# A change to a kernel

A Trainium2 kernel in raw Bass for eight cores. Each change is traced through the code before it is run; then its result is given, and at the end why.

## The inputs

From the reference program:

~~~python
D_MODEL = 2048
BATCH = 8
SEQ = 2048
DEPTH = 1
SSM_WIDTH = D_MODEL // 2
SSM_GROUP = 16
SSM_GROUPS = SSM_WIDTH // SSM_GROUP
SSM_STATE = 64
DT_MIN = 1e-3
DT_MAX = 1e-1
CONV_WIDTH = D_MODEL // 2
CONV_K = 3
D_FF = 5504
EPS = 1e-6
IN_COLS = SSM_WIDTH + 3 * CONV_WIDTH + 2 * D_MODEL
kernel_name = "hybrid_s5_shortconv_macaron_block"
def setup_inputs(seed: int = 0) -> dict:
    key = jax.random.key(seed)
    ks = jax.random.split(key, 32)
    f32 = jnp.float32
    D, F, W, CW, G, N, C = D_MODEL, D_FF, SSM_WIDTH, CONV_WIDTH, SSM_GROUPS, SSM_STATE, SSM_GROUP
    def nrm(k, shape, scale):
        return jax.random.normal(k, shape, f32) * scale
    def gain(k, n):
        return 1.0 + 0.02 * jax.random.normal(k, (n,), f32)
    return {
        "x": jax.random.normal(ks[0], (BATCH, SEQ, D), f32),
        "ffn1_norm": gain(ks[1], D),
        "ffn1_w_gate": nrm(ks[2], (D, F), D ** -0.5),
        "ffn1_w_up": nrm(ks[3], (D, F), D ** -0.5),
        "ffn1_w_down": nrm(ks[4], (F, D), F ** -0.5),
        "mix_norm": gain(ks[5], D),
        "w_in": nrm(ks[6], (D, IN_COLS), D ** -0.5),
        "ssm_lambda_re": -0.5 + 0.01 * jax.random.normal(ks[7], (G, N), f32),
        "ssm_lambda_im": math.pi * jnp.broadcast_to(jnp.arange(N, dtype=f32), (G, N))
                         + 0.01 * jax.random.normal(ks[8], (G, N), f32),
        "ssm_log_dt": jax.random.uniform(ks[9], (G,), f32, math.log(DT_MIN), math.log(DT_MAX)),
        "ssm_b_re": nrm(ks[10], (G, N, C), (2 * C) ** -0.5),
        "ssm_b_im": nrm(ks[11], (G, N, C), (2 * C) ** -0.5),
        "ssm_c_re": nrm(ks[12], (G, C, N), N ** -0.5),
        "ssm_c_im": nrm(ks[13], (G, C, N), N ** -0.5),
        "ssm_d": nrm(ks[14], (W,), 1.0),
        "ssm_w_glu": nrm(ks[15], (W, W), W ** -0.5),
        "ssm_b_glu": nrm(ks[16], (W,), 0.01),
        "ssm_w_out": nrm(ks[17], (W, D), W ** -0.5),
        "conv_w": nrm(ks[18], (CONV_K, CW), CONV_K ** -0.5),
        "conv_b": nrm(ks[19], (CW,), 0.01),
        "conv_w_out": nrm(ks[20], (CW, D), CW ** -0.5),
        "w_o": nrm(ks[21], (D, D), D ** -0.5),
        "ffn2_norm": gain(ks[22], D),
        "ffn2_w_gate": nrm(ks[23], (D, F), D ** -0.5),
        "ffn2_w_up": nrm(ks[24], (D, F), D ** -0.5),
        "ffn2_w_down": nrm(ks[25], (F, D), F ** -0.5),
        "final_norm": gain(ks[26], D),
    }
~~~

## The kernel

This version passes the check below. Parts that the changes do not touch are left out, as marked.

~~~python
import numpy as np
import concourse.bass as bass
import concourse.mybir as mybir
from concourse.bass_utils import run_bass_kernel_spmd
F32 = mybir.dt.float32
BF16 = mybir.dt.bfloat16
AF = mybir.ActivationFunctionType
ALU = mybir.AluOpType
D = 2048
S = 2048
FF = 5504
NF = FF // 128
CH = 1024
NCH = S // CH
NT = CH // 128
L = 8
NM = CH // L
W = 1024
G = 64
TWO_PI = float(2 * np.pi)
MAGIC = 12582912.0
class T:
# ... lines 23 to 33 left out
    def __init__(self, off, size, tiles):
        self.off = off
        self.size = size
        self.tiles = tiles
        self.dead = False
class Prog:
    ENG = ("pe", "act", "dve", "pool", "sp")
    EPOCH = 30000
# ... lines 42 to 49 left out
    def newsem(self, name):
        h = self.nc.alloc_semaphore(name=name)
        self.sems.append(h)
        return len(self.sems) - 1
    def _engev(self, e):
        if self.esem[e] is None or self.ecnt[e] >= self.EPOCH:
            self.esem[e] = self.newsem(f"s_{e}_{len(self.sems)}")
            self.ecnt[e] = 0
        self.ecnt[e] += 1
        return (self.esem[e], self.ecnt[e])
    def _waits(self, eng, reads, writes):
        evs = {}
        for t in reads:
# ... lines 63 to 74 left out
        for s, v in evs.items():
# ... lines 76 to 79 left out
            seen[s] = v
            waits.append((s, v))
        return waits
    def _commit(self, ev, reads, writes):
# ... lines 84 to 87 left out
        for t in reads:
            if t.r.get(s, 0) < v:
                t.r[s] = v
    def op(self, eng, fn, reads=(), writes=()):
        waits = self._waits(eng, reads, writes)
        ev = self._engev(eng)
        self.q[eng].append((waits, fn, (ev[0], 1)))
        self._commit(ev, reads, writes)
        return ev
    def dma(self, eng, fn, reads=(), writes=(), sem_tile=None):
        waits = self._waits(eng, reads, writes)
        st = sem_tile if sem_tile is not None else (writes[0] if writes else reads[0])
        if st.name not in self.dsems:
            self.dsems[st.name] = [self.newsem(f"d_{st.name}"), 0]
        rec = self.dsems[st.name]
        rec[1] += 16
        ev = (rec[0], rec[1])
        self.q[eng].append((waits, fn, (rec[0], 16)))
        self._commit(ev, reads, writes)
        return ev
    def wait_all(self, eng, evs):
        waits = []
        seen = self.seen[eng]
        for s, v in evs:
            if seen.get(s, 0) >= v:
                continue
            seen[s] = v
            waits.append((s, v))
        self.q[eng].append((waits, None, None))
    def emit(self):
        sems = self.sems
        with self.nc.Block() as block:
            def mk(e):
                def body(eng):
                    for waits, fn, inc in self.q[e]:
                        for s, v in waits:
                            eng.wait_ge(sems[s], v)
                        if fn is not None:
                            ins = fn(eng)
# ... lines 127 to 134 left out
C_G1, C_GM, C_G2, C_CW, C_CB, C_SD, C_BG, C_SC2PI = 0, 16, 32, 48, 72, 80, 88, 96
WT = 2048
NB = 16
SWB = 4 * 192 + 4 * 128 + 4 * 256
TBM = NM + 1
def build():
    nc = bass.Bass("TRN2", target_bir_lowering=False)
    P = Prog(nc)
    def din(name, shape, dt=F32):
        return nc.dram_tensor(name, list(shape), dt, kind="ExternalInput").ap()
    def dscr(name, shape, dt):
        return nc.dram_tensor(name, list(shape), dt, kind="Internal").ap()
# ... lines 147 to 163 left out
    iota_d = din("iota", [128, TBM])
    out = nc.dram_tensor("out", [S, D], F32, kind="ExternalOutput").ap()
# ... lines 166 to 171 left out
    x_t = x.rearrange("(c m j) d -> c j m d", c=NCH, j=L)
    out_t = out.rearrange("(c m j) d -> c j m d", c=NCH, j=L)
    Thd = [[T(None, f"hd{i}_{j}") for j in range(4)] for i in range(2 * NT)]
    T_I = [T(None, f"swI{q}") for q in range(8)]
    T_O = [T(None, f"swO{q}") for q in range(8)]
    T_Tp = T(None, "swT")
    T_TAB = [T(None, f"tabd{b}") for b in range(NB)]
# ... lines 179 to 181 left out
    SBB = (nc.sbuf_base + 63) // 64 * 64
    SBE = nc.sbuf_usable_end
    fence = nc.sbuf_tensor("fence", [128, SBE - SBB - 64], mybir.dt.uint8).__enter__()
    handles = {}
    regions = []
    def alloc(name, shape, dt, off, subs=1):
        n = 1
        for s_ in shape[1:]:
            n *= s_
        nbytes = n * (2 if dt == BF16 else 4)
        assert off % 32 == 0 and SBB + off + nbytes <= SBE, (name, off, nbytes)
        key = (name, off, tuple(shape), dt)
        if key not in handles:
            nm = name.rstrip("0123456789_")
            handles[key] = nc.alloc_sbuf_tensor_at(nm, list(shape), dt, offset=SBB + off)
        h = handles[key]
        deps = {}
        keep = []
        for r in regions:
            if r.off < off + nbytes and off < r.off + r.size:
                r.dead = True
                for o in r.tiles:
                    if o.w is not None and deps.get(o.w[0], 0) < o.w[1]:
                        deps[o.w[0]] = o.w[1]
                    for s_, v in o.r.items():
                        if deps.get(s_, 0) < v:
                            deps[s_] = v
                if r.off >= off and r.off + r.size <= off + nbytes:
                    continue
            keep.append(r)
        tiles = [T(h, name if subs == 1 else f"{name}.{i}") for i in range(subs)]
        for t in tiles:
            t.r = dict(deps)
        reg = Region(off, nbytes, tiles)
        for t in tiles:
            t.reg = reg
        keep.append(reg)
        regions[:] = keep
        return tiles[0] if subs == 1 else (h, tiles)
    pb = []
    for i in range(8):
        t = nc.psum_tensor(f"pb{i}", [128, 512], F32).__enter__()
        pb.append(T(t, f"pb{i}"))
    NSLOT = 7
    O_UT = [0, 32768]
    O_RING = 65536
    O_C = O_RING + NSLOT * 4096
    O_VEC, O_IDB, O_CST, O_STAT, O_SM, O_ZC = O_C, O_C + 512, O_C + 768, O_C + 832, O_C + 1088, O_C + 1088 + 7 * 256
    O_A = O_ZC + 64
    assert O_A % 32 == 0
    O_ACT = O_A
    O_SG = O_A + NF * 2048
    O_XQ = O_SG + 4096
    O_HROW = O_XQ + 4096
    O_RES = [O_HROW + 8192 + 2048 * i for i in range(4)] + [O_HROW + 2048 * i for i in range(4)]
    ring = [alloc(f"ring{i}", [128, WT], BF16, O_RING + 4096 * i) for i in range(NSLOT)]
    vec = alloc("vecs", [128, 128], F32, O_VEC)
    identb = alloc("identb", [128, 128], BF16, O_IDB)
    cst = alloc("cst", [128, 4], F32, O_CST)
    stat_h, Tstat = alloc("stat", [128, 64], F32, O_STAT, subs=4)
    sm_h, Tsm = alloc("small", [128, 7, G], F32, O_SM, subs=7)
    I_R, I_INIT, I_LAST, I_COSL, I_SINL, I_T6, I_T7 = range(7)
    zc_h, Tzc = alloc("zcar", [128, 8, 2], F32, O_ZC, subs=8)
    def smv(i):
        return sm_h[:, i, :]
    def col(c):
        return vec.ap[:, c:c + 1]
    class WS:
        def __init__(self):
            self.loads = []
            self.issued = 0
            self.cur = 0
            self.rel = 0
        def add(self, src, n=WT):
            self.loads.append((src, n))
        def pump(self):
            while self.issued < len(self.loads) and self.issued < self.rel + NSLOT:
                src, n = self.loads[self.issued]
                t = ring[self.issued % NSLOT]
                P.dma("pool", lambda e, t=t, src=src, n=n: e.dma_start(out=t.ap[:, 0:n], in_=src, max_dma_last_dim=8192), writes=[t])
                self.issued += 1
        def get(self):
            self.pump()
            t = ring[self.cur % NSLOT]
            assert self.cur < self.issued
            self.cur += 1
            return t
        def done(self, n=1):
            self.rel += n
            self.pump()
    ws = WS()
    DCH = [(k, min(4, NF - k)) for k in range(0, NF, 4)]
# ... lines 274 to 303 left out
    side = []
    def tick(n=1):
        for _ in range(n):
            for g in list(side):
                try:
                    next(g)
                except StopIteration:
                    side.remove(g)
    def drain_side():
        while side:
            tick()
    class Rot:
        def __init__(self, banks):
            self.banks = banks
            self.k = 0
        def next(self):
            b = pb[self.banks[self.k % len(self.banks)]]
            self.k += 1
            return b
    uT = [None, None]
    def new_uT(c):
        uT[c] = alloc(f"uT{c}", [128, 16, CH], BF16, O_UT[c], subs=NT)
    def rstd_ops(k, col0=0):
        st = Tstat[k]
        b = 16 * k
        P.op("act", lambda e: e.activation(out=stat_h[:, b + 1:b + 2], in_=stat_h[:, b:b + 1], func=AF.Sqrt, scale=1.0 / D, bias=cst.ap[:, 0:1]),
             reads=[st, cst], writes=[st])
        P.op("dve", lambda e: e.reciprocal(out=stat_h[:, b + 2:b + 3], in_=stat_h[:, b + 1:b + 2]), reads=[st], writes=[st])
        return stat_h[:, b + 2:b + 3]
    ncnt = [0]
    def hsrc(c, i, src, c0=0, cw=D):
        if src == "x":
            return x_t[c, i][:, c0:c0 + cw], []
        r0 = (c * NT + i) * 128
        return h_d[r0:r0 + 128, c0:c0 + cw], Thd[c * NT + i][c0 // 512:(c0 + cw) // 512]
    def norm_gen(c, src, gcol0, gap=2, first=False):
        new_uT(c)
        uh, ut = uT[c]
        for i in range(NT):
            if first and i % 2:
                hr = alloc("hrowb", [128, D], F32, O_HROW + 8192)
            else:
                hr = alloc("hrow", [128, D], F32, O_HROW)
            ap, rd = hsrc(c, i, src)
            P.dma("sp", lambda e, hr=hr, ap=ap: e.dma_start(out=hr.ap[:], in_=ap), reads=rd, writes=[hr])
            for _ in range(gap):
                yield
            xq = alloc("xqb" if first and i % 2 else "xq", [128, D], BF16, O_SG if first and i % 2 else O_XQ)
            k = ncnt[0] % 4
            ncnt[0] += 1
            st = Tstat[k]
            if first and i % 2 == 0:
                P.op("dve", lambda e, hr=hr, xq=xq, k=k: e.scalar_tensor_tensor(out=xq.ap[:], in0=hr.ap[:], scalar=1.0, in1=hr.ap[:], op0=ALU.mult, op1=ALU.mult,
                                                                               accum_out=stat_h[:, 16 * k:16 * k + 1]),
                     reads=[hr], writes=[xq, st])
            else:
                P.op("act", lambda e, hr=hr, xq=xq, k=k: e.activation(out=xq.ap[:], in_=hr.ap[:], func=AF.Square, accum_out=stat_h[:, 16 * k:16 * k + 1]),
                     reads=[hr], writes=[xq, st])
            rs = rstd_ops(k)
            P.op("act", lambda e, hr=hr, xq=xq, rs=rs: e.activation(out=xq.ap[:], in_=hr.ap[:], func=AF.Copy, scale=rs), reads=[hr, st], writes=[xq])
            for _ in range(gap):
                yield
            for half in range(2):
                bank = pb[6 + half]
                pv = bank.ap[:].bitcast(BF16)
                for q in range(8):
                    kc = half * 8 + q
                    P.op("pe", lambda e, pv=pv, q=q, kc=kc, xq=xq: e.transpose(pv[:, q * 128:(q + 1) * 128], xq.ap[:, kc * 128:(kc + 1) * 128], identb.ap[:]),
                         reads=[xq, identb], writes=[bank])
                g0 = gcol0 + half * 8
                P.op("dve", lambda e, pv=pv, half=half, i=i, g0=g0: e.tensor_tensor(
                        out=uh[:, half * 8:(half + 1) * 8, i * 128:(i + 1) * 128],
                        in0=pv.rearrange("p (k m) -> p k m", k=8),
                        in1=vec.ap[:, g0:g0 + 8].unsqueeze(2).broadcast_to([128, 8, 128]), op=ALU.mult),
                     reads=[bank, vec], writes=[ut[i]])
            if gap:
                yield
    def mm_group(bank, wt, wofs, rhs, n, rd):
        for kc in range(n):
            P.op("pe", lambda e, kc=kc: e.matmul(bank.ap[:], wt.ap[:, wofs + kc * 128:wofs + (kc + 1) * 128], rhs(kc), start=(kc == 0), stop=(kc == n - 1)),
                 reads=[wt] + rd(kc), writes=[bank])
    def u_rhs(c, h):
        uh, ut = uT[c]
        return (lambda kc: uh[:, kc, h * 512:(h + 1) * 512]), (lambda kc: ut[4 * h:4 * h + 4])
    out_evs = []
    def down(c, nf, chunks, lhs, res_src, scale, final=False):
        hfin = []
        if final:
            gf = alloc("gfin", [128, D], F32, O_SG)
            P.dma("sp", lambda e: e.dma_start(out=gf.ap[:], in_=gfin_d), writes=[gf])
            for i in range(NT):
                hfin.append(alloc(f"hfin{i}", [128, D], F32, 8192 * i))
            stf_h, Tstf = alloc("statf", [128, 64], F32, O_STAT, subs=NT)
        for j in range(4):
            res = []
            for i in range(NT):
                t = alloc(f"res{i}", [128, 512], F32, O_RES[i])
                ap, rd = hsrc(c, i, res_src, j * 512, 512)
                P.dma("sp", lambda e, t=t, ap=ap: e.dma_start(out=t.ap[:], in_=ap), reads=rd, writes=[t])
                res.append(t)
            for ck, (f0, n) in enumerate(chunks):
                wt = ws.get()
                for i in range(NT):
                    for q in range(n):
                        f = f0 + q
                        la, lt = lhs(f)
                        P.op("pe", lambda e, i=i, q=q, la=la, f=f, wt=wt: e.matmul(pb[i].ap[:], la[:, i * 128:(i + 1) * 128], wt.ap[:, q * 512:(q + 1) * 512],
                                                                               start=(f == 0), stop=(f == nf - 1)),
                             reads=lt + [wt], writes=[pb[i]])
                    if ck == len(chunks) - 1:
                        t = res[i]
                        if final:
                            hf = hfin[i]
                            dst = hf.ap[:, j * 512:(j + 1) * 512]
                            P.op("dve", lambda e, i=i, t=t, dst=dst: e.scalar_tensor_tensor(out=dst, in0=pb[i].ap[:], scalar=scale, in1=t.ap[:], op0=ALU.mult, op1=ALU.add),
                                 reads=[pb[i], t], writes=[hf])
                            P.op("act", lambda e, dst=dst, t=t, i=i, j=j: e.activation(out=t.ap[:], in_=dst, func=AF.Square, accum_out=stf_h[:, 8 * i + j:8 * i + j + 1]),
                                 reads=[hf], writes=[t, Tstf[i]])
                            if j == 3:
                                b = 8 * i
                                st = Tstf[i]
                                P.op("dve", lambda e, b=b: e.reduce_sum(out=stf_h[:, b + 4:b + 5], in_=stf_h[:, b:b + 4], axis=mybir.AxisListType.X), reads=[st], writes=[st])
                                P.op("act", lambda e, b=b: e.activation(out=stf_h[:, b + 5:b + 6], in_=stf_h[:, b + 4:b + 5], func=AF.Sqrt, scale=1.0 / D, bias=cst.ap[:, 0:1]),
                                     reads=[st, cst], writes=[st])
                                P.op("dve", lambda e, b=b: e.reciprocal(out=stf_h[:, b + 6:b + 7], in_=stf_h[:, b + 5:b + 6]), reads=[st], writes=[st])
                                rs = stf_h[:, b + 6:b + 7]
                                P.op("dve", lambda e, hf=hf, rs=rs: e.scalar_tensor_tensor(out=hf.ap[:], in0=hf.ap[:], scalar=rs, in1=gf.ap[:], op0=ALU.mult, op1=ALU.mult),
                                     reads=[hf, st, gf], writes=[hf])
                                ev = P.dma("sp", lambda e, hf=hf, i=i: e.dma_start(out=out_t[c, i], in_=hf.ap[:]), reads=[hf], sem_tile=hf)
                                out_evs.append(ev)
                        else:
                            P.op("dve", lambda e, i=i, t=t: e.scalar_tensor_tensor(out=t.ap[:], in0=pb[i].ap[:], scalar=scale, in1=t.ap[:], op0=ALU.mult, op1=ALU.add),
                                 reads=[pb[i], t], writes=[t])
                            r0 = (c * NT + i) * 128
                            P.dma("sp", lambda e, t=t, r0=r0, j=j: e.dma_start(out=h_d[r0:r0 + 128, j * 512:(j + 1) * 512], in_=t.ap[:]),
                                  reads=[t], writes=[Thd[c * NT + i][j]], sem_tile=t)
                ws.done()
    def ffn(c, res_src, lead=0, final=False):
        sg = None
        rot = Rot([0, 1, 2, 3])
        act = [None] * NF
        cnt = 0
        seq = [(f, h) for h in range(2) for f in range(lead)] + [(f, h) for f in range(lead, NF) for h in range(2)]
        slots = {}
        left = {}
        for (f, h) in seq:
            if f not in slots:
                slots[f] = (ws.get(), ws.get())
                left[f] = 2
                act[f] = alloc(f"act{f}", [128, CH], BF16, O_ACT + 2048 * f, subs=2)
            rhs, rd = u_rhs(c, h)
            bg, bu = rot.next(), rot.next()
            mm_group(bg, slots[f][0], 0, rhs, 16, rd)
            tick()
            mm_group(bu, slots[f][1], 0, rhs, 16, rd)
            if sg is None and (lead == 0 or f >= lead):
                sg = [alloc(f"sg{i}", [128, 512], F32, O_SG + 2048 * i) for i in range(2)]
            if sg is not None:
                s_ = sg[cnt % 2]
            else:
                s_ = alloc(f"sgx{cnt % 2}", [128, 512], F32, O_ACT + 2048 * (NF - 4 + cnt % 2))
            P.op("act", lambda e, s_=s_, bg=bg: e.activation(out=s_.ap[:], in_=bg.ap[:], func=AF.Silu), reads=[bg], writes=[s_])
            ah, at = act[f]
            P.op("dve", lambda e, s_=s_, bu=bu, ah=ah, h=h: e.tensor_tensor(out=ah[:, h * 512:(h + 1) * 512], in0=bu.ap[:], in1=s_.ap[:], op=ALU.mult),
                 reads=[bu, s_], writes=[at[h]])
            cnt += 1
            left[f] -= 1
            if left[f] == 0:
                ws.done(2)
            tick()
        drain_side()
        down(c, NF, DCH, lambda f: (act[f][0], act[f][1]), res_src, 0.5, final=final)
    def mixer(c):
        o = O_A
        ya_h, Tya = alloc("ya", [128, 8, CH], BF16, o, subs=16)
        yb_h, Tyb = alloc("yb", [128, 8, CH], BF16, o + 16384, subs=16)
        o += 32768
        O_M2 = o
        def bufs(name, shape, dt, n):
            nonlocal o
            sz = 1
            for s_ in shape[1:]:
                sz *= s_
            sz = (sz * (2 if dt == BF16 else 4) + 31) // 32 * 32
# ... lines 488 to 495 left out
        SW = bufs("SW", [128, SWB], BF16, 2)
        TB = bufs("TB", [128, 2, 4, TBM], F32, 2)
        a1 = bufs("a1_", [128, 4, NM], F32, 2)
        a2 = bufs("a2_", [128, 4, NM], F32, 1)
        Z = bufs("Z", [128, 4, TBM], F32, 2)
# ... lines 501 to 528 left out
                        P.dma("sp", lambda e, tb=tb, r0=r0: e.dma_start(out=vb_d[r0:r0 + 128, :], in_=tb.ap[:]), reads=[tb], writes=[T_vb[cb]], sem_tile=tb)
                        P.dma("sp", lambda e, t=t, r0=r0: e.dma_start(out=v_d[r0:r0 + 128, :], in_=t.ap[:]), reads=[t], writes=[T_v[cb]], sem_tile=t)
# ... lines 531 to 611 left out
            P.dma("sp", lambda e: e.dma_start(out=dst, in_=ys.ap[:]), reads=[ys], writes=[T_y[b]], sem_tile=ys)
        def eld(cb):
            r0 = cb * 128
            P.dma("sp", lambda e: e.dma_start(out=v32.ap[:], in_=v_d[r0:r0 + 128, :]), reads=[T_v[cb]], writes=[v32])
            P.dma("sp", lambda e: e.dma_start(out=yre.ap[:], in_=y_d[r0:r0 + 128, :]), reads=[T_y[2 * cb], T_y[2 * cb + 1]], writes=[yre])
# ... lines 617 to 625 left out
        def at(u, fn):
            todo.setdefault(u, []).append(fn)
# ... lines 628 to 654 left out
        def gate(wt, h, q):
            bk = rot2.next()
            rhs, rd = u_rhs(c, h)
            mm_group(bk, wt, 0, rhs, 16, rd)
            t = sab[q][h]
            P.op("act", lambda e: e.activation(out=t.ap[:], in_=bk.ap[:], func=AF.Sigmoid), reads=[bk], writes=[t])
            tick()
# ... lines 662 to 668 left out
        def merge(i, h):
            mh, mt = mg[i]
            sa, sb_ = sab[0][h], sab[1][h]
            P.op("dve", lambda e: e.tensor_tensor(out=mh[:, h * 512:(h + 1) * 512], in0=sa.ap[:], in1=sb_.ap[:], op=ALU.add), reads=[sa, sb_], writes=[mt[h]])
# ... lines 673 to 714 left out
        down(c, 16, [(k, 4) for k in range(0, 16, 4)], lambda f: (mg[f][0], mg[f][1]), "h", 1.0)
    def final_gen(c):
        gf = alloc("gfin", [128, D], F32, O_UT[0])
        P.dma("sp", lambda e: e.dma_start(out=gf.ap[:], in_=gfin_d), writes=[gf])
        for i in range(NT):
# ... lines 720 to 728 left out
            P.op("act", lambda e, hr=hr, xq=xq, k=k: e.activation(out=xq.ap[:], in_=hr.ap[:], func=AF.Square, accum_out=stat_h[:, 16 * k:16 * k + 1]),
                 reads=[hr], writes=[xq, st])
            rs = rstd_ops(k)
            yield
            P.op("dve", lambda e, hr=hr, rs=rs: e.scalar_tensor_tensor(out=hr.ap[:], in0=hr.ap[:], scalar=rs, in1=gf.ap[:], op0=ALU.mult, op1=ALU.mult),
                 reads=[hr, st, gf], writes=[hr])
            ev = P.dma("sp", lambda e, hr=hr, i=i: e.dma_start(out=out_t[c, i], in_=hr.ap[:]), reads=[hr], sem_tile=hr)
            out_evs.append(ev)
            yield
            yield
    def setup_gen():
        O_S = O_UT[1]
        O_H = O_ACT + 26 * 2048
        ho = [O_H]
        def hb(name, shape):
            n = 4
            for s_ in shape[1:]:
                n *= s_
            t = alloc(name, shape, F32, ho[0])
            ho[0] += (n + 31) // 32 * 32
            assert ho[0] <= O_ACT + (NF - 4) * 2048
            return t
        def dve(fn, rd, wr):
            P.op("dve", fn, reads=rd, writes=wr)
        def tt(o, a, b, op, rd, wr):
            P.op("dve", lambda e: e.tensor_tensor(out=o, in0=a, in1=b, op=op), reads=rd, writes=wr)
        def ts(o, a, s1, s2, op0, op1, rd, wr):
            P.op("dve", lambda e: e.tensor_scalar(out=o, in0=a, scalar1=s1, scalar2=s2, op0=op0, op1=op1), reads=rd, writes=wr)
        lam = hb("lam_s", [128, 3, G])
        iota = hb("iota_s", [128, TBM])
        P.dma("sp", lambda e: e.dma_start(out=lam.ap[:], in_=lam_d), writes=[lam])
        P.dma("sp", lambda e: e.dma_start(out=iota.ap[:], in_=iota_d), writes=[iota])
        dve(lambda e: e.memset(smv(I_INIT), 0.0), [], [Tsm[I_INIT]])
        yield
        dt = hb("dt_s", [128, G])
        ld_ = hb("ld_s", [128, G])
        th = hb("th_s", [128, G])
        ph = hb("ph_s", [128, G])
        t0 = hb("t0_s", [128, G])
        t1 = hb("t1_s", [128, G])
        t2 = hb("t2_s", [128, G])
        fre = hb("fre_s", [128, G])
        fim = hb("fim_s", [128, G])
        E9 = hb("E9", [128, 9, G])
        q9 = hb("q9", [128, 2, 9, G])
        P9 = hb("P9", [128, 2, 9, G])
        lre, lim, ldt = lam.ap[:, 0, :], lam.ap[:, 1, :], lam.ap[:, 2, :]
        P.op("act", lambda e: e.activation(out=dt.ap[:], in_=ldt, func=AF.Exp), reads=[lam], writes=[dt])
        ts(lre, lre, -1e-4, None, ALU.min, ALU.bypass, [lam], [lam])
        tt(ld_.ap[:], lre, dt.ap[:], ALU.mult, [lam, dt], [ld_])
        dve(lambda e: e.scalar_tensor_tensor(out=th.ap[:], in0=lim, scalar=1.0 / TWO_PI, in1=dt.ap[:], op0=ALU.mult, op1=ALU.mult), [lam, dt], [th])
        tt(E9.ap[:], ld_.ap[:].unsqueeze(1).broadcast_to([128, 9, G]), iota.ap[:, 0:9].unsqueeze(2).broadcast_to([128, 9, G]), ALU.mult, [ld_, iota], [E9])
        P.op("act", lambda e: e.activation(out=E9.ap[:], in_=E9.ap[:], func=AF.Exp), reads=[E9], writes=[E9])
        P.op("act", lambda e: e.activation(out=smv(I_R), in_=E9.ap[:, 8, :], func=AF.Copy), reads=[E9], writes=[Tsm[I_R]])
        tt(q9.ap[:, 1], th.ap[:].unsqueeze(1).broadcast_to([128, 9, G]), iota.ap[:, 0:9].unsqueeze(2).broadcast_to([128, 9, G]), ALU.mult, [th, iota], [q9])
        ts(q9.ap[:, 0], q9.ap[:, 1], 0.25, None, ALU.add, ALU.bypass, [q9], [q9])
        q9f = q9.ap[:].rearrange("p a b c -> p (a b c)")
# ... lines 786 to 795 left out
        for (dst, add) in ((I_COSL, 0.25), (I_SINL, 0.0)):
# ... lines 797 to 804 left out
        dve(lambda e: e.reciprocal(out=t0.ap[:], in_=t0.ap[:]), [t0], [t0])
        ts(t1.ap[:], are, -1.0, None, ALU.add, ALU.bypass, [P9], [t1])
        tt(fre.ap[:], t1.ap[:], lre, ALU.mult, [t1, lam], [fre])
        tt(t2.ap[:], aim, lim, ALU.mult, [P9, lam], [t2])
        tt(fre.ap[:], fre.ap[:], t2.ap[:], ALU.add, [fre, t2], [fre])
        tt(fre.ap[:], fre.ap[:], t0.ap[:], ALU.mult, [fre, t0], [fre])
        tt(fim.ap[:], aim, lre, ALU.mult, [P9, lam], [fim])
        tt(t2.ap[:], t1.ap[:], lim, ALU.mult, [t1, lam], [t2])
        tt(fim.ap[:], fim.ap[:], t2.ap[:], ALU.subtract, [fim, t2], [fim])
        tt(fim.ap[:], fim.ap[:], t0.ap[:], ALU.mult, [fim, t0], [fim])
        yield
        Q9 = hb("Q9", [128, 4, 9, G])
        fb = [t.ap[:].unsqueeze(1).broadcast_to([128, 9, G]) for t in (fre, fim)]
        tt(Q9.ap[:, 0], P9.ap[:, 0], fb[0], ALU.mult, [P9, fre], [Q9])
        tt(Q9.ap[:, 2], P9.ap[:, 1], fb[1], ALU.mult, [P9, fim], [Q9])
        tt(Q9.ap[:, 0], Q9.ap[:, 0], Q9.ap[:, 2], ALU.subtract, [Q9], [Q9])
        tt(Q9.ap[:, 1], P9.ap[:, 0], fb[1], ALU.mult, [P9, fim], [Q9])
        tt(Q9.ap[:, 2], P9.ap[:, 1], fb[0], ALU.mult, [P9, fre], [Q9])
        tt(Q9.ap[:, 1], Q9.ap[:, 1], Q9.ap[:, 2], ALU.add, [Q9], [Q9])
        ts(Q9.ap[:, 2:4], Q9.ap[:, 0:2], -1.0, None, ALU.mult, ALU.bypass, [Q9], [Q9])
        yield
        lo, hi = slice(0, 64), slice(64, 128)
        so = [O_S]
        def sb_(name, shape, dt_=F32):
            n = 4 if dt_ == F32 else 2
            for s_ in shape[1:]:
                n *= s_
            t = alloc(name, shape, dt_, so[0])
            so[0] += (n + 31) // 32 * 32
            assert so[0] <= O_S + 32768, name
            return t
        def cp(dst, src, rd, wr):
            P.op("dve", lambda e: e.tensor_copy(out=dst, in_=src), reads=rd, writes=wr)
        CK = sb_("CK", [128, G, 16])
# ... lines 839 to 856 left out
        Osb = sb_("Osb", [128, 4, 2, 16, 8], BF16)
        tmp2 = sb_("stmp2", [128, 4, 16, 8])
        for b in range(NB):
            gs = slice(4 * b, 4 * b + 4)
            for v in range(2):
                def cf(k):
                    return coef[k].ap[:, 1:9, gs].rearrange("p e g -> p g e").unsqueeze(2).broadcast_to([128, 4, 16, 8])
                def cc(k):
                    return Ct.ap[:, gs, k, :].unsqueeze(3).broadcast_to([128, 4, 16, 8])
                tt(tmp1.ap[:], cc(0), cf(2 * v), ALU.mult, [Ct, coef[2 * v]], [tmp1])
                tt(tmp2.ap[:], cc(1), cf(2 * v + 1), ALU.mult, [Ct, coef[2 * v + 1]], [tmp2])
                tt(Osb.ap[:, :, v], tmp1.ap[:], tmp2.ap[:], ALU.add, [tmp1, tmp2], [Osb])
            P.dma("sp", lambda e, b=b: e.dma_start(out=SW_d[:, b, 1280:2304], in_=Osb.ap[:].rearrange("p g v c j -> p (g v c j)")),
                  reads=[Osb], writes=[T_O[b // 2]], sem_tile=Osb)
            yield
        so[0] = base1
        Bt = sb_("Bt_s", [128, G, 2, 16])
        idf = sb_("ident_f", [128, 128])
        aP = sb_("aP", [128, 8, G])
        bP = sb_("bP", [128, 8, G])
        P.dma("sp", lambda e: e.dma_start(out=Bt.ap[:], in_=Bt_d), writes=[Bt])
        P.dma("sp", lambda e: e.dma_start(out=idf.ap[:], in_=ident_d), writes=[idf])
        cp(aP.ap[lo], P9.ap[lo, 0, 0:8], [P9], [aP])
        cp(aP.ap[hi], P9.ap[hi, 1, 0:8], [P9], [aP])
        ts(bP.ap[lo], P9.ap[lo, 1, 0:8], -1.0, None, ALU.mult, ALU.bypass, [P9], [bP])
        cp(bP.ap[hi], P9.ap[hi, 0, 0:8], [P9], [bP])
        yield
        yield
        Bp = sb_("Bp", [128, 4, 16, 8])
        bt2 = sb_("bt2", [128, 4, 16, 8])
        Isb = sb_("Isb", [128, 4, 192], BF16)
        for b in range(NB):
            gs = slice(4 * b, 4 * b + 4)
            def pf(t):
                return t.ap[:, ::-1, gs].rearrange("p e g -> p g e").unsqueeze(2).broadcast_to([128, 4, 16, 8])
            def bc(k):
                return Bt.ap[:, gs, k, :].unsqueeze(3).broadcast_to([128, 4, 16, 8])
            tt(Bp.ap[:], bc(0), pf(aP), ALU.mult, [Bt, aP], [Bp])
            tt(bt2.ap[:], bc(1), pf(bP), ALU.mult, [Bt, bP], [bt2])
            tt(Bp.ap[:], Bp.ap[:], bt2.ap[:], ALU.add, [Bp, bt2], [Bp])
            yield
            for g in range(4):
                bg = Bp.ap[:, g].rearrange("p c j -> p (c j)")
                P.op("pe", lambda e, g=g, bg=bg: e.transpose(pb[4].ap[:, g * 128:(g + 1) * 128], bg, idf.ap[:]), reads=[Bp, idf], writes=[pb[4]])
            for g in range(4):
                bg = Bp.ap[:, g].rearrange("p c j -> p (c j)")
                P.op("pe", lambda e, g=g, bg=bg, b=b: e.matmul(pb[5].ap[:, g * 16:(g + 1) * 16], bg, CK.ap[:, 4 * b + g, :], start=True, stop=True), reads=[Bp, CK], writes=[pb[5]])
            pv = pb[4].ap[:].rearrange("p (g s) -> p g s", g=4)
            P.op("act", lambda e, pv=pv: e.activation(out=Isb.ap[:, :, 0:128], in_=pv, func=AF.Copy), reads=[pb[4]], writes=[Isb])
            P.op("act", lambda e, pv=pv: e.activation(out=Isb.ap[:, :, 128:192], in_=pv[:, :, 0:64], func=AF.Copy), reads=[pb[4]], writes=[Isb])
            P.op("act", lambda e, b=b: e.activation(out=Kraw.ap[:, 4 * b:4 * b + 4, :], in_=pb[5].ap[:, 0:64].rearrange("p (g c) -> p g c", g=4), func=AF.Copy), reads=[pb[5]], writes=[Kraw])
            P.dma("sp", lambda e, b=b: e.dma_start(out=SW_d[:, b, 0:768], in_=Isb.ap[:].rearrange("p g s -> p (g s)")),
                  reads=[Isb], writes=[T_I[b // 2]], sem_tile=Isb)
            yield
        so[0] = base1
        shf = sb_("shf", [128, L, 128])
        Tsb = sb_("Tsb", [128, G, 16, 8], BF16)
        shb = sb_("shb", [128, L, 128], BF16)
        P.dma("sp", lambda e: e.dma_start(out=shf.ap[:], in_=shift_d), writes=[shf])
        yield
        cp(shb.ap[:], shf.ap[:], [shf], [shb])
        yield
        for j in range(L):
            for hf in range(2):
                bk = pb[4 + hf]
                gs = slice(32 * hf, 32 * hf + 32)
                P.op("pe", lambda e, j=j, bk=bk, gs=gs: e.matmul(bk.ap[:], shb.ap[:, j, :], Kraw.ap[:, gs, :].rearrange("p g c -> p (g c)"), start=True, stop=True),
                     reads=[shb, Kraw], writes=[bk])
                P.op("act", lambda e, j=j, bk=bk, gs=gs: e.activation(out=Tsb.ap[:, gs, :, j], in_=bk.ap[:].rearrange("p (g c) -> p g c", g=32), func=AF.Copy),
                     reads=[bk], writes=[Tsb])
            yield
        P.dma("sp", lambda e: e.dma_start(out=SW_d[:, :, 768:1280], in_=Tsb.ap[:].rearrange("p (b g) c j -> p b (g c j)", b=NB)), reads=[Tsb], writes=[T_Tp], sem_tile=Tsb)
        so[0] = O_S
        tq = [sb_(f"tq{k}", [128, 2, 4, TBM]) for k in range(2)]
        tr = sb_("tr", [128, 2, 4, TBM])
        trf = tr.ap[:].rearrange("p a g m -> p (a g m)")
        for b in range(NB):
            q_ = tq[b % 2]
            qf = q_.ap[:].rearrange("p a g m -> p (a g m)")
            gs = slice(4 * b, 4 * b + 4)
            tt(q_.ap[:, 1], iota.ap[:].unsqueeze(1).broadcast_to([128, 4, TBM]), ph.ap[:, gs].unsqueeze(2).broadcast_to([128, 4, TBM]), ALU.mult, [iota, ph], [q_])
            ts(q_.ap[:, 0], q_.ap[:, 1], 0.25, None, ALU.add, ALU.bypass, [q_], [q_])
            ts(trf, qf, MAGIC, MAGIC, ALU.add, ALU.subtract, [q_], [tr])
            tt(qf, qf, trf, ALU.subtract, [q_, tr], [q_])
            P.op("act", lambda e, q_=q_: e.activation(out=q_.ap[:, 0], in_=q_.ap[:, 0], func=AF.Sin, scale=TWO_PI), reads=[q_], writes=[q_])
            P.op("act", lambda e, q_=q_: e.activation(out=q_.ap[:, 1], in_=q_.ap[:, 1], func=AF.Sin, scale=col(C_SC2PI)), reads=[q_, vec], writes=[q_])
            P.dma("sp", lambda e, q_=q_, b=b: e.dma_start(out=TAB_d[:, b], in_=q_.ap[:]), reads=[q_], writes=[T_TAB[b]], sem_tile=q_)
            yield
    def seq(*gens):
        for g in gens:
            for _ in g():
                yield
    idf0 = alloc("idf0", [128, 128], F32, O_HROW + 8192 + 7168 - 512)
    P.dma("sp", lambda e: e.dma_start(out=idf0.ap[:], in_=ident_d), writes=[idf0])
    P.dma("sp", lambda e: e.dma_start(out=vec.ap[:], in_=vec_d), writes=[vec])
    P.op("act", lambda e: e.activation(out=identb.ap[:], in_=idf0.ap[:], func=AF.Copy), reads=[idf0], writes=[identb])
    P.op("dve", lambda e: e.memset(cst.ap[:, 0:1], 1e-6), writes=[cst])
    ws.pump()
    for _ in norm_gen(0, "x", C_G1, gap=0, first=True):
        pass
    side.append(seq(lambda: setup_gen(), lambda: norm_gen(1, "x", C_G1)))
    ffn(0, "x", lead=3)
    side.append(norm_gen(0, "h", C_GM))
    ffn(1, "x")
    new_m = norm_gen(1, "h", C_GM)
    side.append(new_m)
    mixer(0)
    side.append(norm_gen(0, "h", C_G2))
    mixer(1)
    side.append(norm_gen(1, "h", C_G2))
    ffn(0, "h")
    side.append(final_gen(0))
    ffn(1, "h", final=True)
# ... lines 970 to 974 left out
    def cols(v, n):
        return np.ascontiguousarray(np.asarray(v, f32).reshape(n, 128).T)
    def tilesA(w, m=128):
        k, n = w.shape
        return np.ascontiguousarray(w.reshape(k // 128, 128, n // m, m).transpose(2, 1, 0, 3).reshape(n // m, 128, (k // 128) * m))
    vec = np.zeros((128, 128), f32)
# ... lines 981 to 1036 left out
        vec=vec, gfin=gfin, lam=lam, Bt=Bt, Ct=Ct, ident=np.eye(128, dtype=f32), perm=perm, shift=shift,
        iota=np.ascontiguousarray(np.broadcast_to(np.arange(TBM, dtype=f32), (128, TBM))),
# ... lines 1039 to 1045 left out
_NC_CACHE = {}
# ... lines 1047 to 1059 left out
def kernel(**inputs):
    return run(inputs, 8).astype(np.float32)
~~~

## The check

Each version is built for the chip and then run in the instruction-level simulator with its race detector on. The run must end, and the outputs must be finite and agree with the reference within bounds. A version can fail by a data race, a semaphore race, a deadlock, NaN or inf, wrong values, a read of memory that it has not written, or a refusal by the build. The simulator fills memory that was never written with NaN and refuses most reads of bytes that still belong to an earlier tile.

## Change 1, to the kernel above

~~~diff
--- before.py
+++ after.py
@@ -229,6 +229,7 @@
     O_VEC, O_IDB, O_CST, O_STAT, O_SM, O_ZC = O_C, O_C + 512, O_C + 768, O_C + 832, O_C + 1088, O_C + 1088 + 7 * 256
     O_A = O_ZC + 64
     assert O_A % 32 == 0
+    O_KEEP = O_A + NF * 2048 + 4096 + 4096 + 16384
     O_ACT = O_A
     O_SG = O_A + NF * 2048
     O_XQ = O_SG + 4096
@@ -336,48 +337,89 @@
             return x_t[c, i][:, c0:c0 + cw], []
         r0 = (c * NT + i) * 128
         return h_d[r0:r0 + 128, c0:c0 + cw], Thd[c * NT + i][c0 // 512:(c0 + cw) // 512]
-    def norm_gen(c, src, gcol0, gap=2, first=False):
+    def sqsum(eng, hr, xq, k):
+        st = Tstat[k]
+        if eng == "dve":
+            P.op("dve", lambda e: e.scalar_tensor_tensor(out=xq.ap[:], in0=hr.ap[:], scalar=1.0, in1=hr.ap[:], op0=ALU.mult, op1=ALU.mult,
+                                                         accum_out=stat_h[:, 16 * k:16 * k + 1]),
+                 reads=[hr], writes=[xq, st])
+        else:
+            P.op("act", lambda e: e.activation(out=xq.ap[:], in_=hr.ap[:], func=AF.Square, accum_out=stat_h[:, 16 * k:16 * k + 1]),
+                 reads=[hr], writes=[xq, st])
+    def scale_rows(hr, xq, k):
+        rs = rstd_ops(k)
+        P.op("act", lambda e: e.activation(out=xq.ap[:], in_=hr.ap[:], func=AF.Copy, scale=rs), reads=[hr, Tstat[k]], writes=[xq])
+    def to_uT(c, i, xq, gcol0, half):
+        uh, ut = uT[c]
+        bank = pb[6 + half]
+        pv = bank.ap[:].bitcast(BF16)
+        for q in range(8):
+            kc = half * 8 + q
+            P.op("pe", lambda e, q=q, kc=kc: e.transpose(pv[:, q * 128:(q + 1) * 128], xq.ap[:, kc * 128:(kc + 1) * 128], identb.ap[:]),
+                 reads=[xq, identb], writes=[bank])
+        g0 = gcol0 + half * 8
+        P.op("dve", lambda e: e.tensor_tensor(out=uh[:, half * 8:(half + 1) * 8, i * 128:(i + 1) * 128],
+                                              in0=pv.rearrange("p (k m) -> p k m", k=8),
+                                              in1=vec.ap[:, g0:g0 + 8].unsqueeze(2).broadcast_to([128, 8, 128]), op=ALU.mult),
+             reads=[bank, vec], writes=[ut[i]])
+    def next_stat():
+        ncnt[0] += 1
+        return (ncnt[0] - 1) % 4
+    def norm_gen(c, src, gcol0, gap=2):
         new_uT(c)
-        uh, ut = uT[c]
         for i in range(NT):
-            if first and i % 2:
-                hr = alloc("hrowb", [128, D], F32, O_HROW + 8192)
-            else:
-                hr = alloc("hrow", [128, D], F32, O_HROW)
+            hr = alloc("hrow", [128, D], F32, O_HROW)
             ap, rd = hsrc(c, i, src)
             P.dma("sp", lambda e, hr=hr, ap=ap: e.dma_start(out=hr.ap[:], in_=ap), reads=rd, writes=[hr])
             for _ in range(gap):
                 yield
-            xq = alloc("xqb" if first and i % 2 else "xq", [128, D], BF16, O_SG if first and i % 2 else O_XQ)
-            k = ncnt[0] % 4
-            ncnt[0] += 1
-            st = Tstat[k]
-            if first and i % 2 == 0:
-                P.op("dve", lambda e, hr=hr, xq=xq, k=k: e.scalar_tensor_tensor(out=xq.ap[:], in0=hr.ap[:], scalar=1.0, in1=hr.ap[:], op0=ALU.mult, op1=ALU.mult,
-                                                                               accum_out=stat_h[:, 16 * k:16 * k + 1]),
-                     reads=[hr], writes=[xq, st])
-            else:
-                P.op("act", lambda e, hr=hr, xq=xq, k=k: e.activation(out=xq.ap[:], in_=hr.ap[:], func=AF.Square, accum_out=stat_h[:, 16 * k:16 * k + 1]),
-                     reads=[hr], writes=[xq, st])
-            rs = rstd_ops(k)
-            P.op("act", lambda e, hr=hr, xq=xq, rs=rs: e.activation(out=xq.ap[:], in_=hr.ap[:], func=AF.Copy, scale=rs), reads=[hr, st], writes=[xq])
+            xq = alloc("xq", [128, D], BF16, O_XQ)
+            k = next_stat()
+            sqsum("act", hr, xq, k)
+            scale_rows(hr, xq, k)
             for _ in range(gap):
                 yield
-            for half in range(2):
-                bank = pb[6 + half]
-                pv = bank.ap[:].bitcast(BF16)
-                for q in range(8):
-                    kc = half * 8 + q
-                    P.op("pe", lambda e, pv=pv, q=q, kc=kc, xq=xq: e.transpose(pv[:, q * 128:(q + 1) * 128], xq.ap[:, kc * 128:(kc + 1) * 128], identb.ap[:]),
-                         reads=[xq, identb], writes=[bank])
-                g0 = gcol0 + half * 8
-                P.op("dve", lambda e, pv=pv, half=half, i=i, g0=g0: e.tensor_tensor(
-                        out=uh[:, half * 8:(half + 1) * 8, i * 128:(i + 1) * 128],
-                        in0=pv.rearrange("p (k m) -> p k m", k=8),
-                        in1=vec.ap[:, g0:g0 + 8].unsqueeze(2).broadcast_to([128, 8, 128]), op=ALU.mult),
-                     reads=[bank, vec], writes=[ut[i]])
-            if gap:
-                yield
+            to_uT(c, i, xq, gcol0, 0)
+            to_uT(c, i, xq, gcol0, 1)
+            yield
+    first_st = {}
+    def first_sq(i):
+        hr = first_st["hx"][i]
+        xq = alloc("xqb" if i % 2 else "xq", [128, D], BF16, O_SG if i % 2 else O_XQ)
+        k = next_stat()
+        sqsum("act" if i % 2 else "dve", hr, xq, k)
+        scale_rows(hr, xq, k)
+        first_st[i] = xq
+    def first_tr(i):
+        to_uT(0, i, first_st[i], C_G1, 0)
+        to_uT(0, i, first_st[i], C_G1, 1)
+    def first_half():
+        new_uT(0)
+        offs = [O_HROW, O_HROW + 8192] + [O_UT[1] + 8192 * q for q in range(4)] + [O_ACT + 8192 * (2 + q) for q in range(2)]
+        first_st["hx"] = [alloc(f"hx{i}", [128, D], F32, offs[i]) for i in range(NT)]
+        for i, hr in enumerate(first_st["hx"]):
+            P.dma("sp", lambda e, hr=hr, i=i: e.dma_start(out=hr.ap[:], in_=x_t[0, i]), writes=[hr])
+        first_sq(0)
+        first_sq(1)
+        for i in range(4):
+            first_tr(i)
+            if i < 2:
+                first_sq(i + 2)
+    def rest_gen():
+        yield
+        first_sq(4)
+        yield
+        first_sq(5)
+        yield
+        first_tr(4)
+        first_sq(6)
+        yield
+        first_tr(5)
+        first_sq(7)
+        yield
+        first_tr(6)
+        yield
+        first_tr(7)
     def mm_group(bank, wt, wofs, rhs, n, rd):
         for kc in range(n):
             P.op("pe", lambda e, kc=kc: e.matmul(bank.ap[:], wt.ap[:, wofs + kc * 128:wofs + (kc + 1) * 128], rhs(kc), start=(kc == 0), stop=(kc == n - 1)),
@@ -386,7 +428,7 @@
         uh, ut = uT[c]
         return (lambda kc: uh[:, kc, h * 512:(h + 1) * 512]), (lambda kc: ut[4 * h:4 * h + 4])
     out_evs = []
-    def down(c, nf, chunks, lhs, res_src, scale, final=False):
+    def down(c, nf, chunks, lhs, res_src, scale, final=False, extra=None):
         hfin = []
         if final:
             gf = alloc("gfin", [128, D], F32, O_SG)
@@ -402,6 +444,8 @@
                 P.dma("sp", lambda e, t=t, ap=ap: e.dma_start(out=t.ap[:], in_=ap), reads=rd, writes=[t])
                 res.append(t)
             for ck, (f0, n) in enumerate(chunks):
+                if extra is not None and 1 <= ck <= 8:
+                    next(extra, None)
                 wt = ws.get()
                 for i in range(NT):
                     for q in range(n):
@@ -438,7 +482,10 @@
                             P.dma("sp", lambda e, t=t, r0=r0, j=j: e.dma_start(out=h_d[r0:r0 + 128, j * 512:(j + 1) * 512], in_=t.ap[:]),
                                   reads=[t], writes=[Thd[c * NT + i][j]], sem_tile=t)
                 ws.done()
-    def ffn(c, res_src, lead=0, final=False):
+        if extra is not None:
+            for _ in extra:
+                pass
+    def ffn(c, res_src, lead=0, final=False, extra=None):
         sg = None
         rot = Rot([0, 1, 2, 3])
         act = [None] * NF
@@ -472,7 +519,7 @@
                 ws.done(2)
             tick()
         drain_side()
-        down(c, NF, DCH, lambda f: (act[f][0], act[f][1]), res_src, 0.5, final=final)
+        down(c, NF, DCH, lambda f: (act[f][0], act[f][1]), res_src, 0.5, final=final, extra=extra)
     def mixer(c):
         o = O_A
         ya_h, Tya = alloc("ya", [128, 8, CH], BF16, o, subs=16)
@@ -738,15 +785,15 @@
             yield
     def setup_gen():
         O_S = O_UT[1]
-        O_H = O_ACT + 26 * 2048
-        ho = [O_H]
-        def hb(name, shape):
+        ho = [O_HROW, O_ACT + 28 * 2048]
+        hend = [O_KEEP, O_ACT + (NF - 4) * 2048]
+        def hb(name, shape, w=0):
             n = 4
             for s_ in shape[1:]:
                 n *= s_
-            t = alloc(name, shape, F32, ho[0])
-            ho[0] += (n + 31) // 32 * 32
-            assert ho[0] <= O_ACT + (NF - 4) * 2048
+            t = alloc(name, shape, F32, ho[w])
+            ho[w] += (n + 31) // 32 * 32
+            assert ho[w] <= hend[w]
             return t
         def dve(fn, rd, wr):
             P.op("dve", fn, reads=rd, writes=wr)
@@ -755,22 +802,20 @@
         def ts(o, a, s1, s2, op0, op1, rd, wr):
             P.op("dve", lambda e: e.tensor_scalar(out=o, in0=a, scalar1=s1, scalar2=s2, op0=op0, op1=op1), reads=rd, writes=wr)
         lam = hb("lam_s", [128, 3, G])
-        iota = hb("iota_s", [128, TBM])
+        iota, ph = keep["iota"], keep["ph"]
         P.dma("sp", lambda e: e.dma_start(out=lam.ap[:], in_=lam_d), writes=[lam])
-        P.dma("sp", lambda e: e.dma_start(out=iota.ap[:], in_=iota_d), writes=[iota])
         dve(lambda e: e.memset(smv(I_INIT), 0.0), [], [Tsm[I_INIT]])
         yield
         dt = hb("dt_s", [128, G])
         ld_ = hb("ld_s", [128, G])
         th = hb("th_s", [128, G])
-        ph = hb("ph_s", [128, G])
         t0 = hb("t0_s", [128, G])
         t1 = hb("t1_s", [128, G])
         t2 = hb("t2_s", [128, G])
         fre = hb("fre_s", [128, G])
         fim = hb("fim_s", [128, G])
-        E9 = hb("E9", [128, 9, G])
-        q9 = hb("q9", [128, 2, 9, G])
+        E9 = hb("E9", [128, 9, G], 1)
+        q9 = hb("q9", [128, 2, 9, G], 1)
         P9 = hb("P9", [128, 2, 9, G])
         lre, lim, ldt = lam.ap[:, 0, :], lam.ap[:, 1, :], lam.ap[:, 2, :]
         P.op("act", lambda e: e.activation(out=dt.ap[:], in_=ldt, func=AF.Exp), reads=[lam], writes=[dt])
@@ -813,7 +858,7 @@
         tt(fim.ap[:], fim.ap[:], t2.ap[:], ALU.subtract, [fim, t2], [fim])
         tt(fim.ap[:], fim.ap[:], t0.ap[:], ALU.mult, [fim, t0], [fim])
         yield
-        Q9 = hb("Q9", [128, 4, 9, G])
+        Q9 = hb("Q9", [128, 4, 9, G], 1)
         fb = [t.ap[:].unsqueeze(1).broadcast_to([128, 9, G]) for t in (fre, fim)]
         tt(Q9.ap[:, 0], P9.ap[:, 0], fb[0], ALU.mult, [P9, fre], [Q9])
         tt(Q9.ap[:, 2], P9.ap[:, 1], fb[1], ALU.mult, [P9, fim], [Q9])
@@ -865,6 +910,8 @@
                     return Ct.ap[:, gs, k, :].unsqueeze(3).broadcast_to([128, 4, 16, 8])
                 tt(tmp1.ap[:], cc(0), cf(2 * v), ALU.mult, [Ct, coef[2 * v]], [tmp1])
                 tt(tmp2.ap[:], cc(1), cf(2 * v + 1), ALU.mult, [Ct, coef[2 * v + 1]], [tmp2])
+                if v == 0:
+                    yield
                 tt(Osb.ap[:, :, v], tmp1.ap[:], tmp2.ap[:], ALU.add, [tmp1, tmp2], [Osb])
             P.dma("sp", lambda e, b=b: e.dma_start(out=SW_d[:, b, 1280:2304], in_=Osb.ap[:].rearrange("p g v c j -> p (g v c j)")),
                   reads=[Osb], writes=[T_O[b // 2]], sem_tile=Osb)
@@ -882,11 +929,12 @@
         cp(bP.ap[hi], P9.ap[hi, 0, 0:8], [P9], [bP])
         yield
         yield
-        Bp = sb_("Bp", [128, 4, 16, 8])
+        Bps = [sb_(f"Bp{k}", [128, 4, 16, 8]) for k in range(2)]
         bt2 = sb_("bt2", [128, 4, 16, 8])
         Isb = sb_("Isb", [128, 4, 192], BF16)
-        for b in range(NB):
+        def bp_ops(b):
             gs = slice(4 * b, 4 * b + 4)
+            Bp = Bps[b % 2]
             def pf(t):
                 return t.ap[:, ::-1, gs].rearrange("p e g -> p g e").unsqueeze(2).broadcast_to([128, 4, 16, 8])
             def bc(k):
@@ -894,7 +942,8 @@
             tt(Bp.ap[:], bc(0), pf(aP), ALU.mult, [Bt, aP], [Bp])
             tt(bt2.ap[:], bc(1), pf(bP), ALU.mult, [Bt, bP], [bt2])
             tt(Bp.ap[:], Bp.ap[:], bt2.ap[:], ALU.add, [Bp, bt2], [Bp])
-            yield
+        def ik_ops(b):
+            Bp = Bps[b % 2]
             for g in range(4):
                 bg = Bp.ap[:, g].rearrange("p c j -> p (c j)")
                 P.op("pe", lambda e, g=g, bg=bg: e.transpose(pb[4].ap[:, g * 128:(g + 1) * 128], bg, idf.ap[:]), reads=[Bp, idf], writes=[pb[4]])
@@ -907,6 +956,13 @@
             P.op("act", lambda e, b=b: e.activation(out=Kraw.ap[:, 4 * b:4 * b + 4, :], in_=pb[5].ap[:, 0:64].rearrange("p (g c) -> p g c", g=4), func=AF.Copy), reads=[pb[5]], writes=[Kraw])
             P.dma("sp", lambda e, b=b: e.dma_start(out=SW_d[:, b, 0:768], in_=Isb.ap[:].rearrange("p g s -> p (g s)")),
                   reads=[Isb], writes=[T_I[b // 2]], sem_tile=Isb)
+        bp_ops(0)
+        yield
+        for b in range(NB):
+            if b + 1 < NB:
+                bp_ops(b + 1)
+            yield
+            ik_ops(b)
             yield
         so[0] = base1
         shf = sb_("shf", [128, L, 128])
@@ -926,18 +982,25 @@
                      reads=[bk], writes=[Tsb])
             yield
         P.dma("sp", lambda e: e.dma_start(out=SW_d[:, :, 768:1280], in_=Tsb.ap[:].rearrange("p (b g) c j -> p b (g c j)", b=NB)), reads=[Tsb], writes=[T_Tp], sem_tile=Tsb)
-        so[0] = O_S
-        tq = [sb_(f"tq{k}", [128, 2, 4, TBM]) for k in range(2)]
-        tr = sb_("tr", [128, 2, 4, TBM])
+    def setup_tables():
+        iota, ph = keep["iota"], keep["ph"]
+        ot = O_UT[0]
+        tq = []
+        for k in range(2):
+            tq.append(alloc(f"tq{k}", [128, 2, 4, TBM], F32, ot))
+            ot += 4160
+        tr = alloc("tr", [128, 2, 4, TBM], F32, ot)
         trf = tr.ap[:].rearrange("p a g m -> p (a g m)")
         for b in range(NB):
             q_ = tq[b % 2]
             qf = q_.ap[:].rearrange("p a g m -> p (a g m)")
             gs = slice(4 * b, 4 * b + 4)
-            tt(q_.ap[:, 1], iota.ap[:].unsqueeze(1).broadcast_to([128, 4, TBM]), ph.ap[:, gs].unsqueeze(2).broadcast_to([128, 4, TBM]), ALU.mult, [iota, ph], [q_])
-            ts(q_.ap[:, 0], q_.ap[:, 1], 0.25, None, ALU.add, ALU.bypass, [q_], [q_])
-            ts(trf, qf, MAGIC, MAGIC, ALU.add, ALU.subtract, [q_], [tr])
-            tt(qf, qf, trf, ALU.subtract, [q_, tr], [q_])
+            P.op("dve", lambda e, q_=q_, gs=gs: e.tensor_tensor(out=q_.ap[:, 1], in0=iota.ap[:].unsqueeze(1).broadcast_to([128, 4, TBM]),
+                                                               in1=ph.ap[:, gs].unsqueeze(2).broadcast_to([128, 4, TBM]), op=ALU.mult), reads=[iota, ph], writes=[q_])
+            P.op("dve", lambda e, q_=q_: e.tensor_scalar(out=q_.ap[:, 0], in0=q_.ap[:, 1], scalar1=0.25, scalar2=None, op0=ALU.add, op1=ALU.bypass), reads=[q_], writes=[q_])
+            yield
+            P.op("dve", lambda e, qf=qf: e.tensor_scalar(out=trf, in0=qf, scalar1=MAGIC, scalar2=MAGIC, op0=ALU.add, op1=ALU.subtract), reads=[q_], writes=[tr])
+            P.op("dve", lambda e, qf=qf: e.tensor_tensor(out=qf, in0=qf, in1=trf, op=ALU.subtract), reads=[q_, tr], writes=[q_])
             P.op("act", lambda e, q_=q_: e.activation(out=q_.ap[:, 0], in_=q_.ap[:, 0], func=AF.Sin, scale=TWO_PI), reads=[q_], writes=[q_])
             P.op("act", lambda e, q_=q_: e.activation(out=q_.ap[:, 1], in_=q_.ap[:, 1], func=AF.Sin, scale=col(C_SC2PI)), reads=[q_, vec], writes=[q_])
             P.dma("sp", lambda e, q_=q_, b=b: e.dma_start(out=TAB_d[:, b], in_=q_.ap[:]), reads=[q_], writes=[T_TAB[b]], sem_tile=q_)
@@ -946,16 +1009,20 @@
         for g in gens:
             for _ in g():
                 yield
-    idf0 = alloc("idf0", [128, 128], F32, O_HROW + 8192 + 7168 - 512)
+    keep = {}
+    keep["iota"] = alloc("iota_s", [128, TBM], F32, O_KEEP)
+    keep["ph"] = alloc("ph_s", [128, G], F32, O_KEEP + 544)
+    idf0 = alloc("idf0", [128, 128], F32, O_KEEP + 800)
     P.dma("sp", lambda e: e.dma_start(out=idf0.ap[:], in_=ident_d), writes=[idf0])
     P.dma("sp", lambda e: e.dma_start(out=vec.ap[:], in_=vec_d), writes=[vec])
     P.op("act", lambda e: e.activation(out=identb.ap[:], in_=idf0.ap[:], func=AF.Copy), reads=[idf0], writes=[identb])
     P.op("dve", lambda e: e.memset(cst.ap[:, 0:1], 1e-6), writes=[cst])
     ws.pump()
-    for _ in norm_gen(0, "x", C_G1, gap=0, first=True):
-        pass
-    side.append(seq(lambda: setup_gen(), lambda: norm_gen(1, "x", C_G1)))
-    ffn(0, "x", lead=3)
+    first_half()
+    P.dma("sp", lambda e: e.dma_start(out=keep["iota"].ap[:], in_=iota_d), writes=[keep["iota"]])
+    tabs = setup_tables()
+    side.append(seq(rest_gen, setup_gen, lambda: norm_gen(1, "x", C_G1)))
+    ffn(0, "x", lead=3, extra=tabs)
     side.append(norm_gen(0, "h", C_GM))
     ffn(1, "x")
     new_m = norm_gen(1, "h", C_GM)
~~~

### Trace

1. The diff, in order.
 - `O_KEEP` is a new offset, past `O_HROW + 16384`.
 - `norm_gen` loses `first`; its body moves into `sqsum`, `scale_rows`, `to_uT` (banks pb6, pb7) and `next_stat`.
 - `first_half`, `first_sq`, `first_tr` and `rest_gen` are new. They use eight `hx` buffers (`O_HROW`, `O_UT[1]`, `O_ACT`), `xq`/`xqb`, and uT[0] sub-tiles 0 to 7.
 - `down` and `ffn` take `extra`, advanced once per chunk.
 - `hb` gets two regions. `iota` and `ph` move to `keep`. E9, q9 and Q9 go to region 1.
 - The O loop gains a yield. `Bp` is doubled, with `bp_ops` and `ik_ops`.
 - The tables move to `setup_tables`, at `O_UT[0]`.
 - The top level calls `first_half`, then queues `seq(rest_gen, setup_gen, norm_gen(1))`.

2. Space at `O_KEEP`. O_C = 65536 + 28672 = 94208, O_ZC = 97088, O_A = 97152. O_KEEP = 97152 + 88064 + 4096 + 4096 + 16384 = 209792. iota takes 516 bytes (next at +544), ph 256 (to +800), idf0 512 (to +1312). The end is 211104. The Trainium skill gives about 208 KiB usable, 212992 bytes, leaving 1888 for the aligned base. `nc.sbuf_base` is not printed, so the exact margin cannot be formed; nothing printed shows an overflow.

3. `hx` overlaps. hx0 and hx1 fill O_HROW to +16384, hx2 to hx5 fill O_UT[1] (4 × 8192 = 32768), and hx6 and hx7 lie at O_ACT + 16384 to + 32768, which is act8 to act15. Could act8 be allocated before hx6 is read? act8 comes at step 16 of `seq`, while `first_sq(7)` runs by the fifth tick. Could setup overwrite hx2 to hx5? `setup_gen` starts only after `rest_gen` ends, and `alloc` copies the old tiles' events into `t.r`. Closed.

4. `xq` rotation. The issue order is sq0, sq1, tr0, sq2, tr1, sq3, tr2, tr3, then sq4, sq5, tr4, sq6, tr5, sq7, tr6, tr7. Buffer xq holds 0, 2, 4, 6: sq2 follows tr0, sq4 follows tr2, sq6 follows tr4. xqb holds 1, 3, 5, 7: sq3 follows tr1, sq5 follows tr3, sq7 follows tr5. Each reallocation therefore inherits the transposes' reads. `sg` at O_SG is first allocated at step 6, where f = 3 reaches `lead`; by then tr7 has been issued. Closed.

5. Are all uT[0] sub-tiles written before the FFN reads them? `first_half` issues tr0 to tr3, so ut[0] to ut[3] have writers. `u_rhs(c, h)` reads `ut[4 * h:4 * h + 4]`: h = 0 needs 0 to 3, h = 1 needs 4 to 7. With lead = 3, `seq` begins (0,0), (1,0), (2,0), (0,1). Each step runs `mm_group(bg...)`, `tick()`, `mm_group(bu...)`, the activation, the multiply, `tick()`: two ticks per step, so six before step 3's first group.

6. The ticks of `rest_gen`, which opens with a bare `yield`.
 - Tick 1 (step 0): runs to that first yield; nothing is issued.
 - Tick 2: `first_sq(4)`.
 - Tick 3 (step 1): `first_sq(5)`.
 - Tick 4: `first_tr(4)`, `first_sq(6)`.
 - Tick 5 (step 2): `first_tr(5)`, `first_sq(7)`.
 - Tick 6: `first_tr(6)`, then the last yield.
 - Tick 7 (step 3, after its gate group): `first_tr(7)`, and on into `setup_gen`.

7. Does any other call advance the generator earlier? `side` holds only the one `seq`, and `tick` calls `next` once per generator. `ws.get` and `ws.done` only pump loads. `drain_side` comes after the loop. The wrapper's first `next` enters `rest_gen` and stops at its first yield, adding no step. So nothing moves tr7 forward.

8. Step 3, (f = 0, h = 1), first issues `mm_group(bg, slots[0][0], 0, rhs, 16, rd)`. Each of its 16 matmuls reads `uh[:, kc, 512:1024]`, including columns 896 to 1023, which belong to ut[7]. The only printed writer of those columns is `to_uT(0, 7, ...)` for halves 0 and 1, recorded later in program order. ut[7] then has no write event, so its tile record has nothing for the matmuls to wait on.

9. Do those bytes hold older data? O_UT[0] is first allocated by `new_uT(0)` in `first_half`. `tq` and `tr` reach it only in `down`. The printed code has no earlier write to columns 896 to 1023, so the memory is unwritten there. Could it be a race instead? The later DVE write of ut[7] takes the matmuls' reads from `t.r` and waits for the PE, so the read comes first on every schedule. The full body of `_waits` is left out, but no printed line supplies a writer.

10. Remaining places. In `hb` region 0, lam 768, eight 256-byte tiles and P9 4608 make 7424 of 16384; region 1 takes 2304 + 4608 + 9216 = 16128 of 22528. Allocations in the omitted setup lines cannot be counted. sgx lies at act39 and act40, beyond region 1's end.

11. `ik_ops(b)` reads `Bps[b % 2]` while `bp_ops(b + 1)` fills the other buffer; b + 2 waits on the same tile's reads. At b = 15 no `bp_ops` is issued. pb4 and pb5 are left before `down` uses them, since `drain_side` precedes it.

12. `setup_tables` has two yields per b, 32 in all; `extra` advances 8 times in each of 4 j passes, and the remainder is drained. tq and tr sit on the dead uT[0], whose readers have been issued. `iota` is loaded and `ph` (written in setup's omitted lines) survives in `keep`. No fault is found there.

13. Weighing. The steps around allocation, `xq`, tables and `Bp` close. The tick count does not: six ticks precede step 3, `first_tr(7)` needs seven, and the gate group for f = 0, h = 1 reads unwritten columns on every schedule. The expected first failure is that read of never-written SBUF.

Verdict before the run: it reads memory that it has not written, or goes out of bounds (chance of passing: 4 in 100).

### Result

The version read memory that it had not written, or went out of bounds.

~~~text
RuntimeError: Attempt to read data for sbuf tensor uT_59 (id: 23) accessed memory that's partially uninitialized
~~~

## Trying a fix

Steps 6, 8 and 13 already found this fault: the uninitialized bytes the message reports in `uT_59` fit uT[0] columns 896 to 1023, lacking `first_tr(7)`. The added bare `yield` opening `rest_gen` makes that call tick 7. A repair must issue it by tick 6; dropping that yield suffices.

~~~diff
--- before.py
+++ after.py
@@ -407,5 +407,4 @@
                 first_sq(i + 2)
     def rest_gen():
-        yield
         first_sq(4)
         yield
~~~

Ticks 1 to 6 now issue sq4; sq5; tr4 and sq6; tr5 and sq7; tr6; tr7. All writers of ut[4] to ut[7] therefore precede the first h = 1 group, and its matmuls wait for them. The order within `xq` and `xqb` is unchanged, and no buffer grows. Setup starts one tick earlier, with `alloc` carrying dependencies over. The remaining risk is a hidden second fault in omitted setup allocations, or in lifetimes that the early stop never reached. Chance of passing: 88 in 100.

The patched version passed the check.

The run confirms that without the opening `yield` all eight sub-tiles of uT[0] have recorded writers before the first h = 1 group. It was not run on a chip. The patch cures the fault and keeps the split prologue; it gives up one tick of distance, with `first_sq(4)` now issued in step 0's first tick. The forecast's worry about left-out setup allocations did not come true in this check.

## Why change 1 failed

The deciding rule comes from the code: `_waits` can act only on events already recorded on the tiles, so a write issued later in program order protects no earlier read. Before the change, `norm_gen(0, "x", C_G1, gap=0, first=True)` ran to its end before `ffn`, which recorded every sub-tile's writes first. A chip would be harmed too: the gate product would use stale bytes there. Not run.

The trace in hindsight. Step 8 decided it, on the tick counts of steps 5 to 7. Steps 5 to 8 hold. Step 1's "advanced once per chunk" is loose, since `1 <= ck <= 8` advances `extra` in eight of the eleven chunks of a pass, which step 12 counts rightly. The result agrees with step 9: the read met unwritten memory. It also settles step 2's margin, since the build reached the simulator. Step 10 left the omitted setup allocations uncounted and step 12 took the write of `ph` from left-out lines; the patched version keeps both and passed.

To carry over. When a prologue is split into a generator that advances by ticks inside the consumer's loop, count the ticks before the first step that reads each late tile. A dependency tracker that records writes in program order cannot wait for a write that is issued later.
